# A change to a kernel

A Trainium2 kernel in raw Bass. Each change is traced through the code before it is run; then its result is given, and at the end why.

## The inputs

From the reference program:

~~~python
D_MODEL = 1024
BATCH = 1
SEQ = 1024
DEPTH = 1
MIX_DIM = D_MODEL
RWKV_HEADS = 8
RWKV_HEAD_DIM = 64
RWKV_DIM = RWKV_HEADS * RWKV_HEAD_DIM
LORA_W = 64
LORA_A = 64
LORA_G = 128
DIFF_HEADS = 4
DIFF_HEAD_DIM = 64
DIFF_DIM = DIFF_HEADS * 2 * DIFF_HEAD_DIM
RWKV_COLS = 3 * RWKV_DIM + LORA_W + LORA_A + LORA_G
DIFF_COLS = 3 * DIFF_DIM
IN_COLS = RWKV_COLS + DIFF_COLS
Q_BLOCK = 128
D_FF = 2816
CONV_WIDTH = 3
DECAY_SCALE = math.exp(-0.5)
RWKV_LN_EPS = 64e-5
NORM_EPS = 1e-6
SUBLN_EPS = 1e-5
NEG_INF = -1e30
CHUNK = 64
HEAD_DIM = 64
H_FOX = 8
H_CHK = 8
W_FOX = H_FOX * HEAD_DIM
W_CHK = H_CHK * HEAD_DIM
LEFT_CHUNKS = 8
MAX_REL = 128
N_REL = 2 * MAX_REL + 1
N_BRANCH = 2
D_FF_2 = 4 * D_MODEL
EPS = 1e-6
NEG = -1e30
N_IN = 3 * W_FOX + H_FOX + 3 * W_CHK + N_BRANCH * D_MODEL
SPLITS = tuple(np.cumsum([W_FOX, W_FOX, W_FOX, H_FOX, W_CHK, W_CHK, W_CHK]).tolist())
_drawn_inputs = setup_inputs
def setup_inputs(seed=0):
    out = dict(first_inputs(seed))
    for name, value in second_inputs(seed + 1).items():
        if name != "x":
            out[name + "_2"] = value
    return out
def setup_inputs(seed=0):
    import zlib
    import numpy as np
    out = dict(_drawn_inputs(seed))
    spreads = {}
    factors = {'k_k': 8.0,
     'ln_x_b': 5.452,
     'lambda_q1': 8.0,
     'conv_b': 3.24,
     'norm1_2': 8.0,
     'rel_bias_2': 3.632,
     'norm2_2': 4.076,
     'final_norm_2': 2.673}
    for name, (base, spread) in spreads.items():
        noise = np.random.default_rng([zlib.crc32(name.encode()), seed]).standard_normal(out[name].shape)
        drawn = base * np.exp(spread * noise) if base else spread * noise
        out[name] = __import__('jax').numpy.asarray(drawn.astype(out[name].dtype))
    for name, factor in factors.items():
        out[name] = (out[name] * factor).astype(out[name].dtype)
    return out
~~~

## The kernel

This version passes the check below. Parts that the changes do not touch are left out, as marked.

~~~python
import math
from contextlib import ExitStack
import numpy as np
import concourse.bass as bass
from concourse import mybir
F32 = mybir.dt.float32
F32R = mybir.dt.float32r
ALU = mybir.AluOpType
ACT = mybir.ActivationFunctionType
AX_X = mybir.AxisListType.X
P = 128
T = 1024
# ... lines 13 to 16 left out
RWKV_TILES = 4
RWKV_HEAD = 64
LORA = 64
DIFF_HEADS = 4
# ... lines 21 to 65 left out
class Steps:
    def __init__(self, sem, names):
        self.sem, self.names, self.at = sem, names, 0
        self.index = {name: k for k, name in enumerate(names)}
        assert len(self.index) == len(names)
    def start(self, eng):
        eng.sem_inc(self.sem, len(self.names))
    def done(self, instruction, name):
        assert self.names[self.at % len(self.names)] == name, (name, self.names[self.at % len(self.names)])
        self.at += 1
        instruction.then_inc(self.sem, 1)
    def wait(self, eng, name, j):
        eng.wait_ge(self.sem, j * len(self.names) + (len(self.names) + self.index[name] + 1))
    def wait_last(self, eng, names, j):
        if names:
            self.wait(eng, max(names, key=self.index.get), j)
    def wait_iterations(self, eng, j):
        eng.wait_ge(self.sem, j * len(self.names) + len(self.names))
def build_program(nc, a, out):
    ctx = ExitStack()
    with ctx:
# ... lines 87 to 90 left out
        def sem(name):
            return ctx.enter_context(nc.semaphore(name))
        def dram(name, shape):
            return nc.dram_tensor(name, shape, F32, kind="Internal").ap()
        xh = at("xh", 0, [P, KT, T], F32R)
        xl = at("xl", 32, [P, KT, T], F32R)
# ... lines 97 to 178 left out
        kk = at("kk", 176, [P, T])
        kb = at("kb", 180, [P, T])
# ... lines 181 to 199 left out
        pc = at("pc", 200.75, [P, 2 * TT])
        rk_heads = at("rk_heads", 205.125, [P, RWKV_TILES, 2])
        pc_diag = at("pc_diag", 44, [P, 2 * TT, CHUNK])
        y_mix = at("y_mix", 140, [P, T])
# ... lines 204 to 280 left out
        def split_hi(act, n, s, first=False):
            act.wait_ge(w_loaded[s], 8 * (n - s) + 16)
            if not first:
                act.wait_ge(mm_done, n - 1)
            nc.scalar.activation(wh[:, s, :, :], wraw[:, s, :, :], ACT.Copy).then_inc(w_hi, 1)
        def split_lo(pool, n, s, first=False):
            pool.wait_ge(w_hi, n + 1)
            nc.gpsimd.tensor_tensor(wl[:, s, :, :], wraw[:, s, :, :], wh[:, s, :, :].bitcast(F32),
                                    ALU.subtract).then_inc(w_lo, 1)
        def unit_products(pe, n, s, ready=None, first=False, x=None, before=None):
            hi, lo = x or (xh, xl)
# ... lines 292 to 294 left out
            for kt in range(KT):
# ... lines 296 to 299 left out
                mm = three_products(2 * s, wh[:, s, kt, :], wl[:, s, kt, :], hi[:, kt, :], lo[:, kt, :],
# ... lines 301 to 369 left out
        def prep_act(act, r, q, gain, ready):
            kt, tile = r % KT, src_first[r % 4] if r < KT else src[:, r % 2, :]
            act.wait_ge(ready[0], ready[1])
            nc.scalar.activation(xh[:, kt, :], tile, ACT.Identity, scale=col(gain, kt)).then_inc(x_hi, 1)
            square_act(act, q, tile)
        def prep_dve(dve, r, q, gain, sums=False):
            kt, tile = r % KT, src_first[r % 4] if r < KT else src[:, r % 2, :]
            dve.wait_ge(x_hi, r + 1)
            nc.vector.scalar_tensor_tensor(out=xl[:, kt, :], in0=tile, scalar=col(gain, kt),
                                           in1=xh[:, kt, :].bitcast(F32), op0=ALU.mult, op1=ALU.subtract)\
# ... lines 380 to 391 left out
        def paced_units(pe, n, s, r0, q0, k):
            def products(u, kt):
                t = (s + u) % 2
                return three_products(2 * t, wh[:, t, kt, :], wl[:, t, kt, :], xh[:, kt, :], xl[:, kt, :],
# ... lines 396 to 413 left out
        gl_ready = sem("gl_ready")
        lora_w_ready = sem("lora_w_ready")
        rkv_ready = sem("rkv_ready")
        gate_w_ready = sem("gate_w_ready")
        masks = sem("masks")
        lora_act = sem("lora_act")
        rk_heads_ready = sem("rk_heads_ready")
        NBLK = TT
        SQUARINGS = 5
        UNIT = 6 * KT
        MASKS = 15
        ROWS = [slice(0, CHUNK), slice(CHUNK, P)]
        pre_pe = Steps(sem("pre_pe"), ["d0", "i0", "d1", "i1"])
        pre_norm = Steps(sem("pre_norm"), ["n0", "n1"])
# ... lines 428 to 435 stand in the diff
        sc_act = Steps(sem("sc_act"), ["tA0", "tA1"])
        sc_dve = Steps(sem("sc_dve"), ["SB00", "SB01", "SB10", "SB11", "SN0", "SN1"])
        rw_pe = Steps(sem("rw_pe"), ["M00", "N00", "M01", "N01", "tV0", "tV1", "N10", "N11", "bonus", "M10", "M11", "W10", "W11",
                                     "N20", "N21", "M20", "M21", "W20", "W21", "N30", "N31", "M30", "M31", "W30",
                                     "W31", "N40", "N41", "SK0", "W40", "W41", "SK1", "W50", "W51", "AV0", "AV1",
                                     "tB0", "tB1", "tK0", "tK1", "X00", "X10", "X01", "X11", "KV", "Phi0", "Phi1", "G",
                                     "Psi"] + [f"S{c}" for c in range(1, 9)] + ["YL"] +
                      [f"S{c}" for c in range(9, 15)] + ["YS"])
        rw_act = Steps(sem("rw_act"), ["m00", "n00", "m01", "n01", "tV0", "tV1", "n10", "n11", "bonus", "m10", "m11",
                                       "n20", "n21", "m20", "m21", "n30", "n31", "m30", "m31", "n40", "n41",
                                       "AV0", "AV1", "tB0", "tB1", "tK0", "tK1", "X00", "X10", "X01", "X11"] +
                       [f"S{c}" for c in range(15)])
        rw_dve = Steps(sem("rw_dve"), ["U10", "V11", "U11", "U20", "V21", "U21", "U30", "V31", "U31", "SK00", "SK01",
                                       "U40", "V41", "U41", "SK10", "SK11", "U50", "U51", "Phi0", "Phi1", "G0", "G1",
                                       "Y0", "Y1"])
        rw_pool = Steps(sem("rw_pool"), ["I0", "I1", "pcI", "bv"])
        out_pe = Steps(sem("out_pe"), ["tY0", "tY1", "gate0", "gate1"])
# ... lines 453 to 458 stand in the diff
        def rkv_of(j, k):
            return rkv[:, k, :] if j else rkv0[k][:, :]
        def lora_bank(j, k):
            return 3 + 4 * k if j else k
        def norm_bank(j, h):
            return 2 + 4 * h if j else 4 + h
        def prepare_pe(pe, j, what):
            mm = nc.tensor.matmul
            if what == "lora0" or what == "lora1":
                h = int(what[-1])
                half = slice(h * HALF, (h + 1) * HALF)
                if h == 0:
                    pe.wait_ge(lora_w_ready, 32 * j + 32)
                if h == 0 and j:
                    rw_act.wait(pe, "bonus", j - 1)
                elif h == 1:
# ... lines 475 to 478 left out
                elif h == 1:
                    pre_act.wait(pe, "a0", j)
                pre_pe.done(mm(ps[:, lora_bank(j, 1), :], lora_w[64:128, :], wa[64:128, half], start=True, stop=True), f"i{h}")
            else:
# ... lines 483 to 485 left out
                for h in range(2):
                    pre_norm.done(mm(ps[:, norm_bank(j, h), :], headones[:, :], kk[:, h * HALF:(h + 1) * HALF], start=True,
                                   stop=True), f"n{h}")
        def scores_of_block(pe, j, b):
            if b == 0:
                pre_dve.wait(pe, "Bt", j)
                if j:
                    rw_dve.wait(pe, "G1", j - 1)
            elif b == 4 and j == 0:
# ... lines 495 to 535 left out
        def level_pe(pe, j, l, what):
# ... lines 537 to 543 left out
            elif what == "W":
# ... lines 545 to 578 left out
        def out_bank(j):
            return 3 if j == RWKV_TILES - 1 else 1
        def turn_out_pe(pe, j):
            out_dve.wait(pe, "norm", j)
            for h in range(2):
                for i in range(4):
                    ins = nc.tensor.transpose(ps[:, out_bank(j) + 4 * h, i * P:(i + 1) * P], yb[:, 4 * h + i, :, :],
                                              ident[:, :])
                out_pe.done(ins, f"tY{h}")
        def gate_pe(pe, j):
            pe.wait_ge(gate_w_ready, 16 * j + 16)
            out_act.wait(pe, "ln1", j)
            for h in range(2):
                out_pe.done(nc.tensor.matmul(ps[:, out_bank(j) + 4 * h, :], gate_w[:, :],
                                             gl[:, h * HALF:(h + 1) * HALF], start=True, stop=True), f"gate{h}")
        def out_first(pe, tiles):
            n = U_OUT
# ... lines 596 to 603 stand in the diff
            if kt == 3:
                mm.then_inc(mm_done, 1)
        def x_products_pe(pe, j, hh, g):
            for i in range(4):
                b = 4 * g + i
                for r in range(2):
                    ins = tile64(ps[ROWS[r], 4 * hh + g, i * P:(i + 1) * P], mm_um[ROWS[r], hh, b, 0, :],
                                 mm_av[ROWS[r], b, hh, :, :], start=True, stop=True)
            rw_pe.done(ins, f"X{hh}{g}")
        def local_outputs_pe(pe, j, b):
            for part in range(2):
                for hh in range(2):
                    for r in range(2):
                        left, right = ((mm_sb[ROWS[r], hh, b, 1, :], mm_x[ROWS[r], hh, b, 1, :]) if part == 0 else
                                       (mm_sk[ROWS[r], hh, b, 1, :], v_t[ROWS[r], b, ROWS[hh]]))
# ... lines 619 to 622 left out
        def rwkv_pe(pe, j):
            last = j == RWKV_TILES - 1
# ... lines 625 to 631 left out
            for b in range(NBLK):
                ins = nc.tensor.matmul(ps[:, 3, 2 * b:2 * b + 2], (rkv[:, 0, :] if j else kk)[:, b * P:(b + 1) * P], rk_heads[:, j, :],
# ... lines 634 to 647 left out
            pre_dve.wait(pe, "Kt", j)
# ... lines 649 to 718 left out
            for c in range(1, 15):
# ... lines 720 to 727 left out
                elif not last:
# ... lines 729 to 747 left out
        def prepare_act(act, j, what):
            if what[:4] == "lora":
                h = int(what[-1])
                half = slice(h * HALF, (h + 1) * HALF)
                if h == 0:
                    pre_dve.wait(act, "A", j - 1)
# ... lines 754 to 757 left out
            elif what == "ksq":
                act.wait_ge(rkv_ready, 48 * j + 48)
                pre_dve.wait(act, "Bt", j - 1)
                pre_root.done(fn_act(kk[:, :], rkv_of(j, 1), ACT.Square, scale=col("k_k", j)), "ksq")
            elif what == "root":
                for h in range(2):
                    pre_norm.wait(act, f"n{h}", j)
                    pre_root.done(fn_act(kb[:, h * HALF:(h + 1) * HALF], ps[:, norm_bank(j, h), :], ACT.Sqrt), f"r{h}")
            else:
                pre_dve.wait(act, "pc", j - 1)
# ... lines 768 to 799 left out
        def square_out_act(act, j):
            out_dve.wait(act, "center", j)
            out_act.done(fn_act(y_sq[:, :, :, :], yb[:, :, :, :], ACT.Square), "square")
        def root_out_act(act, j):
            out_dve.wait(act, "var", j)
            out_act.done(fn_act(y_rs[:, :, :], y_rs[:, :, :], ACT.Sqrt, bias=small[:, 1:2], scale=1.0 / CHUNK), "root")
        def ln_act(act, j):
            for h in range(2):
                out_pe.wait(act, f"tY{h}", j)
                out_act.done(fn_act(y_mix[:, h * HALF:(h + 1) * HALF], ps[:, out_bank(j) + 4 * h, :], ACT.Identity,
                                    bias=col("ln_x_b", j), scale=col("ln_x_w", j)), f"ln{h}")
        def hi_act(act, j):
            out_dve.wait(act, "gate1", j)
            out_act.done(fn_act(xh[:, j, :], y_mix[:, :], ACT.Copy), "hi")
        def rwkv_act(act, j):
            last = j == RWKV_TILES - 1
# ... lines 816 to 870 left out
        def prepare_dve(dve, j, what):
            tt, stt = nc.vector.tensor_tensor, nc.vector.scalar_tensor_tensor
            done = pre_dve.done
            k = rkv_of(j, 1)
            if what == "sum":
                pre_act.wait(dve, "w1", j)
                pre_act.wait(dve, "Pi", j - 1)
                pre_sum.done(nc.vector.tensor_tensor_scan(css[:, :], chunk_mask[:, :], sg[:, :], 0.0, ALU.mult, ALU.add), "css")
                pre_sum.wait(dve, "css", j)
                pre_sum.done(tt(sg[:, :], css[:, :], sg[:, :], ALU.subtract), "cp")
            elif what == "clamp":
                pre_root.wait(dve, "r1", j)
                done(nc.vector.tensor_scalar(kb[:, :], kb[:, :], 1e-12, None, ALU.max), "clamp")
                pre_dve.wait(dve, "clamp", j)
            elif what[:2] == "rc":
                part = kb[:, int(what[2]) * (T // 4):(int(what[2]) + 1) * (T // 4)]
                done(nc.vector.reciprocal(part, part), what)
            elif what == "keys":
                pre_dve.wait(dve, "rc3", j)
                pre_norm.wait(dve, "n1", j)
                done(stt(out=kk[:, :], in0=k, scalar=col("k_k", j), in1=kb[:, :], op0=ALU.mult, op1=ALU.mult), "kk")
                pre_dve.wait(dve, "kk", j)
                pre_act.wait(dve, "a1", j)
                done(tt(kb[:, :], kk[:, :], iclr[:, :], ALU.mult), "kb")
            elif what == "mixed":
                pre_dve.wait(dve, "kb", j)
                done(nc.vector.tensor_scalar(iclr[:, :], iclr[:, :], 1.0, col("k_a", j), ALU.subtract, ALU.mult), "ka")
                pre_dve.wait(dve, "ka", j)
                done(stt(out=k, in0=iclr[:, :], scalar=1.0, in1=k, op0=ALU.add, op1=ALU.mult), "km")
            elif what == "decayed":
                pre_act.wait(dve, "Pp", j)
                rw_pe.wait(dve, "SK1", j - 1)
                rw_dve.wait(dve, "G1", j - 1)
                done(stt(out=ar[:, :, 0, :], in0=blocks(kk[:, :]), scalar=-1.0, in1=blocks(sg[:, :]), op0=ALU.mult,
# ... lines 905 to 910 stand in the diff
                done(tt(ktl[:, :], k, dec_inv[:, :], ALU.mult), "Kt")
                rw_pool.wait(dve, "pcI", j - 1)
                done(nc.vector.tensor_copy(pc[:, 0:T // CHUNK], dec[:, CHUNK - 1:T:CHUNK]), "pc")
        def scores_dve(dve, j):
            tt = nc.vector.tensor_tensor
            both = causal2[:, :, :].unsqueeze(1).broadcast_to([P, 4, 2, CHUNK])
            for g in range(2):
                sc_pe.wait(dve, f"SB{g}", j)
                for hh in range(2):
                    bank = ps[:, 4 * hh + 2 * g, :].rearrange("p (b k c) -> p b k c", b=4, k=2)
                    sc_dve.done(tt(mm_sb[:, hh, 4 * g:4 * g + 4, :, :], bank, both, ALU.mult), f"SB{g}{hh}")
        def strict_scores_dve(dve, j):
            sc_pe.wait(dve, "SN", j)
            for hh in range(2):
# ... lines 925 to 949 left out
        def gate_dve(dve, j):
            for h in range(2):
                out_pe.wait(dve, f"gate{h}", j)
                out_act.wait(dve, f"ln{h}", j)
                part = slice(h * HALF, (h + 1) * HALF)
                out_dve.done(nc.vector.tensor_tensor(y_mix[:, part], ps[:, out_bank(j) + 4 * h, :], y_mix[:, part], ALU.mult),
                             f"gate{h}")
        def center_dve(dve, j):
# ... lines 958 to 963 left out
            out_dve.done(tt(yb[:, :, :, :], yb[:, :, :, :],
                            y_mean[:, :, :].unsqueeze(3).broadcast_to([P, NBLK, 2, CHUNK]), ALU.subtract), "center")
# ... lines 966 to 968 left out
        def var_dve(dve, j):
            out_act.wait(dve, "square", j)
            out_dve.done(nc.vector.tensor_reduce(y_rs[:, :, :], y_sq[:, :, :, :], AX_X, ALU.add), "var")
        def scale_dve(dve, j):
            out_act.wait(dve, "root", j)
# ... lines 974 to 978 left out
        def rwkv_dve(dve, j):
            tt = nc.vector.tensor_tensor
            last = j == RWKV_TILES - 1
# ... lines 982 to 986 left out
            if j == 0:
                for s in range(2):
                    dve.wait_ge(stage_stored[s], STAGES1)
                prepare_dve(dve, 0, "ends")
# ... lines 991 to 993 left out
            if not last:
                prepare_dve(dve, j + 1, "sum")
# ... lines 996 to 999 left out
            if not last:
                prepare_dve(dve, j + 1, "clamp")
                prepare_dve(dve, j + 1, "rc0")
            level_dve(dve, j, 5)
            if not last:
                prepare_dve(dve, j + 1, "rc1")
                prepare_dve(dve, j + 1, "rc2")
            if j:
                gate_dve(dve, j - 1)
            if not last:
                prepare_dve(dve, j + 1, "rc3")
                prepare_dve(dve, j + 1, "keys")
            for r in range(2):
                rw_pe.wait(dve, f"Phi{r}", j)
                rw_pool.wait(dve, "pcI", j)
                rw_dve.done(tt(mm_phi[:, r:2 * NBLK:2, :], ps[:, 2 + 4 * r, :].rearrange("p (b c) -> p b c", b=NBLK),
                               pc_diag[:, r:2 * NBLK:2, :], ALU.add), f"Phi{r}")
            rw_pe.wait(dve, "G", j)
            for r in range(2):
# ... lines 1019 to 1026 stand in the diff
            rw_pool.wait(dve, "bv", j)
            for hh in range(2):
                rw_dve.done(tt(yb[:, :, hh, :], ps[:, 1 + 4 * hh, :].rearrange("p (b c) -> p b c", b=NBLK),
                               yb[:, :, hh, :], ALU.add), f"Y{hh}")
            if last:
# ... lines 1032 to 1037 stand in the diff
            rw_pe.wait(pool, "tK1", j - 1)
            pre_dve.wait(pool, "Bt", j)
            pre_pool.done(tt(chunks(bhc), chunks(bt), ends, ALU.mult), "Bh")
            pre_dve.wait(pool, "Kt", j)
            pre_pool.done(tt(chunks(khc), chunks(ktl), ends, ALU.mult), "Kh")
        def prepare_pool(pool, j):
            tt = nc.gpsimd.tensor_tensor
            if j:
# ... lines 1046 to 1052 stand in the diff
            out_pool.done(nc.gpsimd.tensor_tensor(xl[:, j, :], y_mix[:, :], xh[:, j, :].bitcast(F32), ALU.subtract),
                          "lo")
        def rwkv_pool(pool, j):
            tt = nc.gpsimd.tensor_tensor
            rw_pe.wait(pool, "YS", j - 1)
            for hh in range(2):
                sc_dve.wait(pool, f"SB1{hh}", j)
                rw_pool.done(tt(mm_um[:, hh, :, 0, :], mm_sb[:, hh, :, 0, :],
                                head_ident[:, :].unsqueeze(1).broadcast_to([P, NBLK, CHUNK]), ALU.add), f"I{hh}")
            if j == 0:
                for s in range(2):
                    pool.wait_ge(stage_stored[s], STAGES1)
                key_ends_pool(pool, 0)
            pre_dve.wait(pool, "pc", j)
            rw_dve.wait(pool, "Phi1", j - 1)
            rw_pool.done(tt(pc_diag[:, :, :], head_ident[:, :].unsqueeze(1).broadcast_to([P, 2 * NBLK, CHUNK]),
                            pc[:, :].unsqueeze(2).broadcast_to([P, 2 * NBLK, CHUNK]), ALU.mult), "pcI")
            rw_act.wait(pool, "bonus", j)
            out_pe.wait(pool, "tY1", j - 1)
            rw_pool.done(tt(yb[:, :, :, :], v_t[:, :, :].rearrange("p b (h c) -> p b h c", h=2),
                            bonus[:, :, :].unsqueeze(3).broadcast_to([P, NBLK, 2, CHUNK]), ALU.mult), "bv")
            if j:
# ... lines 1075 to 1082 stand in the diff
        lam_pe = sem("lam_pe")
        HEADS1, FIRST1 = DIFF_HEADS, 12
        ORDER1 = [*range(14, 26), 12, 13, 0, 4, 8, 1, 5, 9, 2, 6, 10, 3, 7, 11]
        THREE1 = [[12], [12], [12], [12], [12, 12], [12, 12], [12, 12], [12, 12]]
        LEAD1, TAIL1 = [12, 12], [24, 12, 12, 12, 12, 48]
        BEGIN1 = [6, 6, 6, 6]
        FILL1 = [[[0], [6], [6], [6], *THREE1[4:]], [[6], *THREE1[1:]], [[6], *THREE1[1:]],
                 [[6], *THREE1[1:6], [6, 6], [6, 6]]]
        def groups1(n):
            return range(n // 4 + 1)
        def unit_ends1():
            ends, made = {}, sum(LEAD1)
            for b in range(HEADS1):
                made += BEGIN1[b]
                for n in range(TT):
# ... lines 1098 to 1104 left out
        ENDS1 = unit_ends1()
# ... lines 1106 to 1159 left out
        d1_pe, d1_act, d1_dve = (Steps(sem(name), names)
# ... lines 1161 to 1174 left out
        def stage1_free(eng, u):
            if u == 0:
                eng.wait_ge(src_stored[1], 16 * 4)
            elif u >= 2 and u - 2 < 8:
                eng.wait_ge(hl1_lo, u - 1)
            elif u >= 2:
                eng.wait_ge(stage_stored[u % 2], 16 * ((u - 2 - 8) // 2 + 1))
        def d1_program_pe(pe):
# ... lines 1183 to 1185 left out
            def fill(count):
                for _ in range(count):
                    u, k = divmod(made[0], UNIT)
                    n = FIRST1 + u
# ... lines 1190 to 1195 left out
                    x = (xh, xl, xh)[part]
# ... lines 1197 to 1205 left out
            def scores(b, n):
# ... lines 1207 to 1210 left out
                elif b:
# ... lines 1212 to 1241 left out
            def output(b, n):
# ... lines 1243 to 1248 left out
                elif b:
# ... lines 1250 to 1257 left out
            pe.wait_ge(evac_done, FIRST1)
# ... lines 1259 to 1295 left out
        def d1_program_act(act):
# ... lines 1297 to 1335 left out
            for b in range(HEADS1):
# ... lines 1337 to 1340 left out
                for n in range(TT):
                    if n == 1 and b:
                        root(b - 1)
                    d1_pe.wait(act, f"t{b}{n}0", 0)
                    if n >= 2:
                        d1_pe.wait(act, f"o{b}{n - 2}", 0)
                    elif b:
                        d1_pe.wait(act, f"o{b - 1}{TT - 2 + n}", 0)
                    size = min(n + 1, 4) * P
                    d1_act.done(fn(pt1[:, n % 2, 0:size], ps[:, 4, 0:size], ACT.Copy), f"pt{b}{n}0")
                    if n in (2, 3) and b:
                        output(b - 1, n - 2)
                    if n == 5 and b:
                        store(b - 1)
                    if n + 1 < TT:
                        scale(b, n + 1)
                    if n + 2 < TT:
# ... lines 1358 to 1368 stand in the diff
            output(b, 0)
            output(b, 1)
            act.wait_ge(lora_ready, 16)
            nc.scalar.activation(wa[0:64, :], wa[0:64, :], ACT.Tanh).then_inc(lora_act, 1)
            store(b)
            prepare_act(act, 0, "ksq")
            split_hi(act, IN_TILES - 1, 1)
            prepare_act(act, 0, "root")
            prepare_act(act, 0, "lora0")
            prepare_act(act, 0, "lora1")
            act.wait_ge(gl_ready, 16)
            nc.scalar.activation(gl[:, :], gl[:, :], ACT.Sigmoid).then_inc(lora_act, 1)
            split_hi(act, IN_TILES, 0)
            prepare_act(act, 0, "decays")
        def d1_program_dve(dve):
# ... lines 1384 to 1424 left out
            def low(b, h):
                d1_act.wait(dve, f"ot{b}{h}", 0)
                d1_dve.done(stt(out=ost1_lo[:, h, :], in0=ps[:, 4, :], scalar=small[:, 4:5],
                                in1=ost1[:, h, :].bitcast(F32), op0=ALU.mult, op1=ALU.subtract), f"lo{b}{h}")
            def evac(u):
                dve.wait_ge(mm_done, FIRST1 + u + 1)
                if u == 13:
                    dve.wait_ge(parked1_stored, 32 * HEADS1)
                elif u == 12:
                    d1_pe.wait(dve, f"o{HEADS1 - 1}{TT - 1}", 0)
                elif u:
# ... lines 1436 to 1441 left out
            def shift(count=None):
                for u in shifts[:count]:
                    tile = ORDER1[FIRST1 + u]
                    dve.wait_ge(evac_done, FIRST1 + u + 1)
                    dve.wait_ge(shift_done, 1)
                    if u < 12:
                        nc.vector.tensor_tensor(diff_t[:, :], shifted[:, 0:T], shifted[:, 1:T + 1], ALU.subtract)\
                            .then_inc(shift_done, 1)
                    else:
# ... lines 1451 to 1454 left out
                        nc.vector.tensor_tensor(diff_t[:, 1:T], of[:, 0:T - 1], of[:, 1:T], ALU.subtract)\
# ... lines 1456 to 1466 left out
            for b in range(HEADS1):
# ... lines 1468 to 1472 left out
                for n in range(TT):
# ... lines 1474 to 1491 left out
                    for u in ENDS1.get((b, n), ()):
                        evac(u)
                    if n == TT - 1 and b + 1 < HEADS1:
                        slope(b + 1)
                        maxima(b + 1, 0)
            b = HEADS1 - 1
            output(b, TT - 1)
            shift()
            normed(b)
            low(b, 0)
            low(b, 1)
            evac(11)
            shift()
            for what in ("clamp", "rc0", "rc1", "rc2", "rc3", "sum"):
# ... lines 1506 to 1514 stand in the diff
        def d1_loads(sp, b):
            if b:
                d1_pe.wait(sp, f"s{b - 1}{TT - 1}", 0)
                d1_pe.wait(sp, f"tv{b - 1}1", 0)
            for to, of, m, to_half, of_half in ((qs1, qk1_hi, 0, 0, 0), (qs1, qk1_lo, 0, 1, 0), (qs1, qk1_lo, 1, 0, 1),
                                                (qs1, qk1_hi, 1, 1, 1), (kh1, qk1_hi, 0, 0, 0), (kh1, qk1_hi, 0, 1, 0),
                                                (kh1, qk1_hi, 1, 0, 1), (kh1, qk1_hi, 1, 1, 1)):
                tile = b if to is qs1 else 4 + b
                sp.dma_start(to[ROWS[to_half], m, :].bitcast(F32), of[tile][ROWS[of_half], :]).then_inc(d1_loaded, 16)
            sp.dma_start(kl1[:, :].bitcast(F32), qk1_lo[4 + b]).then_inc(d1_loaded, 16)
            sp.dma_start(vraw1[:, :], proj1[22 + b]).then_inc(d1_loaded, 16)
        def d1_program_sp(sp):
            for b in range(HEADS1 + 1):
                for n in range(TT if b < HEADS1 else 1):
                    if n == 5 and b + 1 < HEADS1:
                        d1_loads(sp, b + 1)
                    if b == HEADS1 - 1 and n == TT - 1:
# ... lines 1532 to 1537 left out
                        for k in (1, 0, 2):
                            sp.dma_start(rkv0[k][:, :], proj1[RWKV_TILES * k]).then_inc(rkv_ready, 16)
                    for u in ENDS1.get((b, n), ()):
                        if u + 3 < 16:
                            load_w(sp, FIRST1 + u + 3, (u + 3) % 2, source1(FIRST1 + u + 3))
                        sp.wait_ge(stage_ready, u + 1)
                        sp.dma_start(proj1[ORDER1[FIRST1 + u]], stage1[:, u % 2, :]).then_inc(stage_stored[u % 2], 16)
        def d1_reload(sp):
            last = RWKV_TILES - 1
# ... lines 1547 to 1550 left out
            pre_dve.wait(sp, "Kt", last)
            for t in range(3):
                load(t, 0, xh)
            rw_pe.wait(sp, "YS", last)
            for t in range(2):
                load(t, 1, xl)
            out_dve.wait(sp, "var", last)
            for t in range(2, 4):
                load(t, 1, xl)
            out_pe.wait(sp, "tY1", last)
            load(3, 0, xh)
# ... lines 1562 to 1603 left out
        def a2_names():
            pe, act, dve = ["tv00", "s00", "tv01", "s01"], ["vt00", "vt01", "ex000", "ex001"], ["mx000", "mx001"]
            for b in range(PAIRS):
# ... lines 1607 to 1611 left out
                for n in range(TT):
# ... lines 1613 to 1620 left out
                    if n == 0 and b:
                        dve.append(f"xl{b - 1}1")
                    for m in range(2):
                        pe += [f"t{b}{n}{m}{g}" for g in groups_of(b, n)]
                        copies = [f"pt{b}{n}{m}{g}" for g in groups_of(b, n)]
                        if m and n == 5:
                            copies.insert(1, f"xl{b}0")
# ... lines 1628 to 1641 left out
            dve.append(f"xl{PAIRS - 1}1")
            return pe, act, dve
        a2_pe, a2_act, a2_dve = (Steps(sem(name), names)
# ... lines 1645 to 1666 left out
        def stage_free(eng, u):
# ... lines 1668 to 1670 left out
            elif of_qk(u - 2):
# ... lines 1672 to 1681 left out
        def a2_program_pe(pe):
# ... lines 1683 to 1685 left out
            def fill(count):
                for _ in range(count):
# ... lines 1688 to 1695 left out
                    x = (xh, xl, xh)[part]
# ... lines 1697 to 1707 left out
            def scores(b, n):
# ... lines 1709 to 1712 left out
                elif b:
# ... lines 1714 to 1744 left out
            def outputs(b, pair):
# ... lines 1746 to 1749 left out
                if pair == 0 and b:
                    a2_dve.wait(pe, f"xl{b - 1}1", 0)
                elif pair == 2:
                    a2_dve.wait(pe, f"xl{b}0", 0)
                for kb in range(old[0], new[-1] + 1):
                    lo = 0 if kb in old else P
                    hi = 2 * P if kb in new else P
                    at_ = pair % 2 * 2 * P
                    for m in range(2):
                        ins = mm(ps[ROWS[m], 5, at_ + lo:at_ + hi], vt2[b % 2][:, kb, ROWS[m]],
                                 pt2[:, pair % 2, kb, m, lo:hi], start=kb == old[0], stop=True, skip_group_check=True)
# ... lines 1761 to 1793 left out
        def a2_program_act(act):
# ... lines 1795 to 1808 left out
            def output(b, h):
# ... lines 1810 to 1813 left out
                else:
                    to = xh[:, b, h * HALF:(h + 1) * HALF]
                a2_act.done(fn(to, ps[:, 5, :], ACT.Copy), f"ot{b}{h}")
            def store(b, h):
# ... lines 1818 to 1820 left out
                a2_dve.wait(act, f"xl{b}{h}", 0)
# ... lines 1822 to 1824 left out
            for b in range(PAIRS):
# ... lines 1826 to 1828 left out
                for n in range(TT):
# ... lines 1830 to 1840 left out
                    for part in range(2):
                        for u in UNIT_ENDS.get((b, n, part), ()):
                            split_hi(act, U_GATES + u + 2, (U_GATES + u) % 2)
# ... lines 1844 to 1870 left out
        def a2_program_dve(dve):
# ... lines 1872 to 1897 left out
            def low(b, h):
                a2_act.wait(dve, f"ot{b}{h}", 0)
                if b < PAIRS - 1:
                    dve.wait_ge(parked_stored[h], 32 * b)
                    lo, hi = ost_lo[:, h, :], ost[:, h, :]
                else:
                    part = slice(h * HALF, (h + 1) * HALF)
                    lo, hi = xl[:, b, part], xh[:, b, part]
                a2_dve.done(nc.vector.tensor_tensor(lo, ps[:, 5, :], hi.bitcast(F32), ALU.subtract), f"xl{b}{h}")
            def gate_lo(u):
# ... lines 1908 to 1910 left out
                nc.vector.tensor_tensor(wl[:, n % 2, :, :], wraw[:, n % 2, :, :], wh[:, n % 2, :, :].bitcast(F32),
                                        ALU.subtract).then_inc(w_lo, 1)
# ... lines 1913 to 1918 left out
            for b in range(PAIRS):
                maxima(b, 1)
                for n in range(TT):
# ... lines 1922 to 1935 left out
                    for u in UNIT_ENDS.get((b, n, 0), ()):
# ... lines 1937 to 1943 left out
                    evicts += UNIT_ENDS.get((b, n, 1), ())
# ... lines 1945 to 1952 left out
                    lows = [u for part in range(2) for u in UNIT_ENDS.get((b, n, part), ())]
# ... lines 1954 to 1982 left out
        def a2_program_sp(sp):
            for b in range(PAIRS):
                for n in range(TT):
# ... lines 1986 to 1989 left out
                    for part in range(2):
                        for u in UNIT_ENDS.get((b, n, part), ()):
# ... lines 1992 to 1996 left out
            for t in range(PAIRS - 1):
                for h in range(2):
                    sp.wait_ge(parked_stored[h], 32 * (t + 1))
                sp.dma_start(xh[:, t, :].bitcast(F32), parked[t, 0]).then_inc(park_loaded[t], 16)
                sp.dma_start(xl[:, t, :].bitcast(F32), parked[t, 1]).then_inc(park_loaded[t], 16)
# ... lines 2002 to 2047 left out
        def post_norm(dve, k, post_gain, r0, q0, pre_gain):
            dve.wait_ge(spread_done, 2 * k + 2)
            post_scale(dve, 0)
            for kt in range(KT):
# ... lines 2052 to 2056 left out
                else:
                    dve.wait_ge(added, KT * (k + 1))
                    dve.wait_ge(x_hi, r0 + kt)
                    nc.vector.tensor_scalar(xh[:, kt, :], src[:, kt % 2, :], col(pre_gain, kt), None, ALU.mult)\
# ... lines 2061 to 2085 left out
        def split_down_lo(pool, d):
            pool.wait_ge(d_hi, d + 1)
            nc.gpsimd.tensor_tensor(dl[:, :, :], draw[:, :, :], dh[:, :, :].bitcast(F32), ALU.subtract)\
# ... lines 2089 to 2093 left out
        def split_last_lo(pool, d):
            pool.wait_ge(d_hi, d + 1)
            nc.gpsimd.tensor_tensor(dl_last[:, :, :], draw[:, :, :], dh_last[:, :, :].bitcast(F32), ALU.subtract)\
# ... lines 2097 to 2102 left out
        def down_products(pe, steps, c, d, par, hi=None, lo=None, behind=False):
            hi, lo = hi or dh, lo or dl
            pe.wait_ge(d_lo, d + 2)
            steps.wait(pe, "l1", c)
            for m in range(KT):
                down_bank_free(pe, d, m, behind)
                if behind and m == KT - 1:
                    mm = half_products(pe, 4 + 2 * (m % 2),
                                       [(hi[:, kt, m * P:(m + 1) * P], lo[:, kt, m * P:(m + 1) * P],
                                         fh[:, par, kt, :], fl[:, par, kt, :]) for kt in range(2)])
                for kt in range(0 if behind and m == KT - 1 else 2):
                    mm = three_products(4 + 2 * (m % 2), hi[:, kt, m * P:(m + 1) * P], lo[:, kt, m * P:(m + 1) * P],
                                        fh[:, par, kt, :], fl[:, par, kt, :], kt == 0, kt == 1)
                mm.then_inc(down_done, 1)
        def token_products(pe, steps, c, d, par, hi=None, lo=None, behind=False):
            hi, lo = hi or dh, lo or dl
            pe.wait_ge(d_lo, d + 2)
            steps.wait(pe, "l1", c)
            for m in range(TT):
                down_bank_free(pe, d, m, behind)
                t = slice(m * P, (m + 1) * P)
                for kt in range(2):
                    mm = three_products(4 + 2 * (m % 2), fh[:, par, kt, t], fl[:, par, kt, t], hi[:, kt, :],
                                        lo[:, kt, :], kt == 0, kt == 1)
                mm.then_inc(down_done, 1)
        def turn_residual(pe, kt):
# ... lines 2129 to 2132 left out
            elif kt == 1:
# ... lines 2134 to 2189 left out
        ff1_act = Steps(sem("ff1_act"), [f"{x}{t}" for t in range(2) for x in ("cg", "cv", "ge", "h")])
        ff1_dve = Steps(sem("ff1_dve"), [f"{x}{t}" for t in range(2) for x in ("ag", "bg", "av", "bv", "m", "l")])
        ff2_act = Steps(sem("ff2_act"), [f"h{t}" for t in range(2)])
        ff2_dve = Steps(sem("ff2_dve"), [f"{x}{t}" for t in range(2) for x in ("r", "l")])
        def ff1_dve_chunk(dve, c, par, d=None, last=None):
            for t in range(2):
# ... lines 2196 to 2232 left out
                ff1_dve.done(nc.vector.tensor_tensor(fl[:, par, t, :], cb[:, 1, :],
                                                     fh[:, par, t, :].bitcast(F32), ALU.subtract), f"l{t}")
# ... lines 2235 to 2237 left out
        def ff1_act_chunk(act, c, par, last=False, begun=False):
            for t in range(2):
                if t and not last:
                    split_down_hi(act, c)
                for r, x in enumerate("gv"):
# ... lines 2243 to 2245 left out
                    if k or not begun:
                        split_hi(act, n + 2, r)
# ... lines 2248 to 2264 left out
        def ff2_dve_chunk(dve, c, par, d=None, last=None):
            for t in range(2):
# ... lines 2267 to 2284 left out
                ff2_dve.done(nc.vector.tensor_tensor(fl[:, par, t, :], cb[:, 1, :],
                                                     fh[:, par, t, :].bitcast(F32), ALU.subtract), f"l{t}")
# ... lines 2287 to 2289 left out
        def ff2_act_chunk(act, c, par, last=False, first=False):
            for t in range(2):
# ... lines 2292 to 2294 left out
                if not last:
                    split_hi(act, n + 2, (U_UP2 + t) % 2)
# ... lines 2297 to 2307 left out
        def _(sp):
# ... lines 2309 to 2316 left out
            for n in range(2, FIRST1 + 3):
# ... lines 2318 to 2322 left out
                if n == FIRST1 + 1:
# ... lines 2324 to 2335 left out
            def rwkv_loads(j):
                if j >= 2:
                    pre_dve.wait(sp, "Kt", j - 1)
                    rw_pe.wait(sp, "bonus", j - 1)
                for k in range(3):
                    sp.dma_start(rkv[:, k, :], proj1[RWKV_TILES * k + j]).then_inc(rkv_ready, 16)
# ... lines 2342 to 2351 left out
            for j in range(1, RWKV_TILES):
# ... lines 2353 to 2357 left out
            gate_weights(RWKV_TILES - 1)
# ... lines 2359 to 2458 left out
        def _(pool):
# ... lines 2460 to 2493 left out
            nc.gpsimd.tensor_tensor(rk_heads[:, :, :],
                                    headones[:, 0:P:CHUNK].unsqueeze(1).broadcast_to([P, RWKV_TILES, 2]),
                                    col("r_k", 0, RWKV_TILES).unsqueeze(2).broadcast_to([P, RWKV_TILES, 2]), ALU.mult)\
# ... lines 2497 to 2506 left out
            for n in range(2, IN_TILES + 1):
                split_lo(pool, n, n % 2)
                c = n - 2
                if c < 8:
                    pool.wait_ge(hl1_hi, c + 1)
                    if c >= 2:
                        pool.wait_ge(lo1_stored[c % 2], 16 * (c // 2))
                    nc.gpsimd.tensor_tensor(ls1[:, c % 2, :], stage1[:, c % 2, :], hs1[:, c % 2, :].bitcast(F32),
                                            ALU.subtract).then_inc(hl1_lo, 1)
            prepare_pool(pool, 0)
            for j in range(RWKV_TILES):
                rwkv_pool(pool, j)
                if j == 0:
                    split_lo(pool, IN_TILES + 1, 1)
            for n in range(U_OUT + 2, U_UP + 2):
                split_lo(pool, n, n % 2)
            pool.wait_ge(x_lo, 16)
            for k in range(2, 6):
# ... lines 2525 to 2535 stand in the diff
                split_lo(pool, U_UP + 4 * (DOWN1 - 1) + k, k % 2)
            split_last_lo(pool, DOWN1 - 1)
            split_lo(pool, U_QKV2 + 1, (U_QKV2 + 1) % 2)
            pool.wait_ge(x_lo, 24)
            nc.gpsimd.memset(fa_ones[:, :], 1.0).then_inc(fa_set, 1)
            pool.wait_ge(rel_loaded, 16)
            nc.gpsimd.memset(rel[:, 0:REL - N_REL + 1], 0.0).then_inc(fa_set, 1)
            nc.gpsimd.memset(rel[:, REL:REL_ROW], 0.0).then_inc(fa_set, 1)
            pool.wait_ge(fa_set, 3)
            first = REL - N_REL + 1
            nc.gpsimd.tensor_scalar(rel[:, 0:first], rel[:, 0:first], rel[:, first:first + 1], None, ALU.add)\
                .then_inc(rel_filled, 1)
            nc.gpsimd.memset(tri[:, :], 0.0).then_inc(tri_made, 1)
            pool.wait_ge(tri_made, 1)
            nc.gpsimd.affine_select(out=tri[:, :], in_=tri[:, :], compare_op=ALU.is_ge, fill=NEG,
                                    base=0, pattern=[[-1, P]], channel_multiplier=1).then_inc(tri_made, 1)
            for u in range(QKV2):
                split_lo(pool, U_QKV2 + 2 + u, (U_QKV2 + u) % 2)
                if of_qk(u):
# ... lines 2555 to 2558 left out
                    nc.gpsimd.tensor_tensor(ls[:, u % 2, :], stage[:, u % 2, :], hs[:, u % 2, :].bitcast(F32),
                                            ALU.subtract).then_inc(hl_lo, 1)
# ... lines 2561 to 2569 left out
        def _(act):
            for steps in (pre_act, pre_root, sc_act, rw_act, out_act, d1_act, a2_act, ff1_act,
# ... lines 2572 to 2578 left out
            split_hi(act, 0, 0, first=True)
            for kt in range(KT):
                s = kt % 2
                if kt == 4:
                    split_hi(act, 1, 1, first=True)
# ... lines 2584 to 2589 left out
            for u in range(FIRST1):
                s = u % 2
                split_hi(act, u + 2, s)
# ... lines 2593 to 2603 left out
            for j in range(RWKV_TILES):
                rwkv_act(act, j)
                if j == 0:
                    split_hi(act, IN_TILES + 1, 1)
            for kt in range(KT):
                n = U_OUT + kt
                if kt < KT - 1:
                    split_hi(act, n + 2, n % 2)
# ... lines 2612 to 2620 left out
            split_hi(act, U_UP + 1, 1)
            post_norm_act(act, 0, 8, 16, "ln_ffn_pre")
            stat_root_act(act, 2)
            split_hi(act, U_UP + 2, 0)
# ... lines 2625 to 2636 left out
            split_hi(act, U_FA + 2, U_FA % 2)
            rstd_copy_act(act, 4)
            split_hi(act, U_QKV2 + 2, U_QKV2 % 2)
# ... lines 2640 to 2648 left out
            for u in range(QKV2):
                k = u % 2
                if u:
                    split_hi(act, U_QKV2 + 2 + u, (U_QKV2 + k) % 2)
# ... lines 2653 to 2663 left out
            for m in range(KT):
# ... lines 2665 to 2668 left out
                split_hi(act, n + 2, n % 2)
                act.wait_ge(merged_done, m + 1)
                nc.scalar.activation(xh2[:, m, :], merged[:, m % 2, :], ACT.Copy).then_inc(m_hi, 1)
            for kt in range(KT):
                n = U_OUT2 + kt
                split_hi(act, n + 2, n % 2)
# ... lines 2675 to 2686 left out
        def _(pe):
# ... lines 2688 to 2695 left out
            for kt in range(KT + 2):
# ... lines 2697 to 2706 left out
                if k >= 0:
# ... lines 2708 to 2711 left out
                    mm = three_products(0, wh[:, 0, k, :], wl[:, 0, k, :], xh[:, k, :], xl[:, k, :], k == 0, k == KT - 1)
# ... lines 2713 to 2715 left out
            for n in range(2, FIRST1):
# ... lines 2717 to 2722 left out
            for j in range(RWKV_TILES):
# ... lines 2724 to 2730 left out
            half_products(pe, 2 * s, [(wh[:, s, kt, :], wl[:, s, kt, :], xh[:, kt, :], xl[:, kt, :])
# ... lines 2732 to 2758 left out
            for m in range(KT):
# ... lines 2760 to 2763 left out
                for kt in range(KT):
                    if m == 0 and kt < PAIRS - 1:
                        pe.wait_ge(park_loaded[kt], 32)
                    elif m == 0:
                        a2_dve.wait(pe, f"xl{PAIRS - 1}1", 0)
                    b = kt // 4
                    mm = three_products(4 * b + 2 * s, wh[:, s, kt, :], wl[:, s, kt, :], xh[:, kt, :], xl[:, kt, :],
# ... lines 2771 to 2802 left out
        def _(dve):
            for steps in (pre_dve, pre_sum, sc_dve, rw_dve, out_dve, d1_dve, a2_dve, ff1_dve,
# ... lines 2805 to 2822 left out
            nc.vector.scalar_tensor_tensor(out=lam_dots[:, 2:3], in0=lam_dots[:, 1:2], scalar=-LAM_INIT,
                                           in1=lam_dots[:, 0:1], op0=ALU.add, op1=ALU.subtract).then_inc(lam_dve, 1)
# ... lines 2825 to 2842 left out
            for u in range(FIRST1):
# ... lines 2844 to 2852 left out
            for j in range(RWKV_TILES):
# ... lines 2854 to 2890 left out
            nc.vector.tensor_tensor(fa[:, :], fa_abs[:, :], cneg[:, :], ALU.subtract).then_inc(fa_dve, 1)
# ... lines 2892 to 2898 left out
            for m in range(KT):
# ... lines 2900 to 2916 left out
                nc.vector.tensor_tensor(xl2[:, m, :], merged[:, m % 2, :], xh2[:, m, :].bitcast(F32),
                                        ALU.subtract).then_inc(m_lo, 1)
# ... lines 2919 to 2962 left out
~~~

## The check

Each version is built for the chip and then run in the instruction-level simulator with its race detector on. The run must end, and the outputs must be finite and agree with the reference within bounds. A version can fail by a data race, a semaphore race, a deadlock, NaN or inf, wrong values, a read of memory that it has not written, or a refusal by the build. The simulator fills memory that was never written with NaN and refuses most reads of bytes that still belong to an earlier tile.

## Change 1, to the kernel above

~~~diff
--- before.py
+++ after.py
@@ -428,8 +428,8 @@
         pre_act = Steps(sem("pre_act"), ["w0", "a0", "w1", "a1", "P", "Pi", "Pp"])
         pre_root = Steps(sem("pre_root"), ["ksq", "r0", "r1"])
         pre_sum = Steps(sem("pre_sum"), ["css", "cp"])
-        pre_dve = Steps(sem("pre_dve"), ["clamp", "rc0", "rc1", "rc2", "rc3", "kk", "kb", "ka", "km",
-                                         "A", "R", "Bt", "Kt", "pc"])
+        pre_dve = Steps(sem("pre_dve"), ["clamp", "rc0", "rc1", "rc2", "rc3", "kk", "kb", "A", "R", "Bt",
+                                         "ka", "km", "Kt", "pc"])
         pre_pool = Steps(sem("pre_pool"), ["Bh", "Kh"])
         pre_z = Steps(sem("pre_z"), ["z"])
         sc_pe = Steps(sem("sc_pe"), ["SB0", "SB1", "SN", "tA0", "tA1"])
@@ -453,6 +453,7 @@
         out_act = Steps(sem("out_act"), ["square", "root", "ln0", "ln1", "hi"])
         out_dve = Steps(sem("out_dve"), ["sum", "mean", "center", "var", "rr", "norm", "gate0", "gate1"])
         out_pool = Steps(sem("out_pool"), ["lo"])
+        last_lo = sem("last_lo")
         block = ctx.enter_context(nc.Block())
         def tile64(to, left, right, **kw):
             return nc.tensor.matmul(to, left, right, **kw)
@@ -596,8 +597,10 @@
             for kt in tiles:
                 if kt == 0:
                     pe.wait_ge(w_lo, n + 1)
-                if kt < RWKV_TILES:
+                if kt < RWKV_TILES - 1:
                     out_pool.wait(pe, "lo", kt)
+                elif kt == RWKV_TILES - 1:
+                    pe.wait_ge(last_lo, 1)
                 else:
                     pe.wait_ge(park1_loaded[kt - RWKV_TILES], 32)
                 mm = three_products(0, wh[:, n % 2, kt, :], wl[:, n % 2, kt, :], xh[:, kt, :], xl[:, kt, :], kt == 0, kt == 3)
@@ -905,6 +908,7 @@
                          op1=ALU.mult), "A")
                 done(tt(ar[:, :, 1, :], blocks(rkv_of(j, 0)), blocks(dec[:, :]), ALU.mult), "R")
                 pre_pool.wait(dve, "Kh", j - 1)
+                pre_dve.wait(dve, "kb", j)
                 done(tt(bt[:, :], kb[:, :], dec_inv[:, :], ALU.mult), "Bt")
             else:
                 pre_dve.wait(dve, "km", j)
@@ -1019,8 +1023,8 @@
                 rw_dve.done(tt(mm_g[:, :, ROWS[r]], ps[:, 4 * r, :].rearrange("p (b c) -> p b c", b=NBLK),
                                ar[:, :, 1, ROWS[r]], ALU.add), f"G{r}")
             if not last:
+                prepare_dve(dve, j + 1, "decayed")
                 prepare_dve(dve, j + 1, "mixed")
-                prepare_dve(dve, j + 1, "decayed")
                 scores_dve(dve, j + 1)
                 prepare_dve(dve, j + 1, "ends")
             rw_pe.wait(dve, "YS", j)
@@ -1032,6 +1036,9 @@
                 center_dve(dve, j)
                 norm_dve(dve, j)
                 gate_dve(dve, j)
+                out_act.wait(dve, "hi", j)
+                nc.vector.tensor_tensor(xl[:, j, :], y_mix[:, :], xh[:, j, :].bitcast(F32), ALU.subtract)\
+                    .then_inc(last_lo, 1)
         def key_ends_pool(pool, j):
             tt = nc.gpsimd.tensor_tensor
             ends = dec[:, CHUNK - 1:T:CHUNK].unsqueeze(2).broadcast_to([P, T // CHUNK, CHUNK])
@@ -1046,7 +1053,7 @@
                 key_ends_pool(pool, j)
                 pre_z.done(tt(rkv[:, 0, :], rkv[:, 0, :], rkv[:, 1, :], ALU.mult), "z")
             else:
-                pre_dve.wait(pool, "Bt", 0)
+                pre_dve.wait(pool, "km", 0)
                 pre_z.done(tt(kk[:, :], rkv_of(0, 0), rkv_of(0, 1), ALU.mult), "z")
         def lo_pool(pool, j):
             out_act.wait(pool, "hi", j)
@@ -1075,8 +1082,6 @@
                 lo_pool(pool, j - 1)
             if j < RWKV_TILES - 1:
                 prepare_pool(pool, j + 1)
-            else:
-                lo_pool(pool, j)
         lam_loaded = sem("lam_loaded")
         lam_dve = sem("lam_dve")
         lam_act = sem("lam_act")
@@ -1358,11 +1363,11 @@
                         exps(b, n + 2)
                     if n:
                         square(b, n - 1)
-                    for u in ENDS1.get((b, n), ()):
-                        split_hi(act, FIRST1 + u + 2, u % 2)
                     if n == TT - 1 and b + 1 < HEADS1:
                         values(b + 1)
                         exps(b + 1, 0)
+                    for u in ENDS1.get((b, n), ()):
+                        split_hi(act, FIRST1 + u + 2, u % 2)
             b = HEADS1 - 1
             square(b, TT - 1)
             root(b)
@@ -1506,9 +1511,9 @@
                 prepare_dve(dve, 0, what)
             evac(12)
             prepare_dve(dve, 0, "keys")
-            prepare_dve(dve, 0, "mixed")
             prepare_dve(dve, 0, "decayed")
             evac(13)
+            prepare_dve(dve, 0, "mixed")
             scores_dve(dve, 0)
             strict_scores_dve(dve, 0)
             shift()
@@ -2525,11 +2530,12 @@
                 if k == 4:
                     for kt in range(KT):
                         nc.gpsimd.memset(y[:, kt, :], 0.0).then_inc(y_zero, 1)
+                if k == 5:
                     split_down_lo(pool, 0)
                 split_lo(pool, U_UP + k, k % 2)
             with pool.Fori(1, DOWN1 - 1) as c:
                 for k in range(2, 6):
-                    if k == 4:
+                    if k == 5:
                         split_down_lo(pool, c)
                     split_lo(pool, U_UP + 4 * c + k, k % 2)
             for k in range(2, 6):
~~~

### Trace

1. Hunks, in order.
 - `pre_dve` names: `A, R, Bt` now stand before `ka, km`. Indices become kk 5, kb 6, A 7, R 8, Bt 9, ka 10, km 11; Kt 12 and pc 13 keep theirs.
 - New semaphore `last_lo`.
 - `out_first`: for kt 3 the PE waits `last_lo >= 1`, not `out_pool` "lo".
 - `decayed`: a wait on "kb" before `Bt`.
 - `rwkv_dve`: `decayed` before `mixed`.
 - `rwkv_dve`, last tile: DVE computes `xl[:, 3, :]`.
 - `prepare_pool(0)`: waits "km", not "Bt".
 - `rwkv_pool`: last `lo_pool` removed.
 - `d1_program_act`: `split_hi` follows `values`/`exps` at n = 7.
 - `d1_program_dve`: `mixed` after `evac(13)`.
 - Pool feed-forward: `split_down_lo` moves from before the k=4 split to before the k=5 split.

2. Does the trace order match `Steps.done`? For j=0: clamp, rc0..rc3, `keys` (kk, kb), `decayed` (A, R, Bt), `mixed` (ka, km), then `ends` (Kt, pc) in `rwkv_dve(0)`. For j+1: clamp to rc3, keys, decayed, mixed, ends. Both equal the new list, so the assertion holds.

3. Operands on DVE. A reads `kk`; `keys` waited "kk" before issuing kb. Bt reads `kb`, whose write is the instruction kb. The old path reached "kb" through `mixed`; the new `pre_dve.wait(dve, "kb", j)` replaces it. ka reads `iclr`: "a1" was waited in `keys`, and `mixed` waits "kb". km overwrites `k`, which kk read; that instruction finished before kb issued. Kt waits "km". All same-engine dependencies have a semaphore; by the Trainium skill's Vector engine page the DRAIN does not make a same-engine read after write safe.

4. Who used A or Bt as a sign that ka and km were over? `prepare_act` lora waits `pre_dve` "A", j-1, and ACT then refills `iclr` (a0, a1). Old A = 9 exceeded km = 8; now A = 7 is below ka = 10. Can ACT overwrite `iclr` while ka or km of the previous tile still uses it? PE's `lora0` for j waits `rw_act` "bonus", j-1, and ACT needs that product for its output. The bonus matmul reads `kk` at j=0, or `rkv[:, 0, :]` otherwise, both written by `z`. For tile 0, z waits `pre_dve` "km". For tiles 1 and 2, `prepare_pool` runs `key_ends_pool` first, whose Kt wait precedes z, and Kt waits km. So km(j-1) → z → PE bonus → ACT bonus → lora0 → ACT a0. The PE wait on `pre_z` and the ACT wait on d0/i0 are in left-out lines, but the data those instructions read cannot be had earlier. The suspicion closes through the changed "km" wait.

5. The other Bt users. `ksq` rewrites `kk`; its DVE readers A and kb precede Bt. z(0) also writes `kk`, and PE's bonus reads it; the old Bt wait on both sides did not order that pair either, so its order comes from the bonus chain in left-out ACT lines, unchanged. `root` rewrites `kb` after `ksq`, hence after Bt. PE scores read only `ar` and `bt` after Bt; Bh reads `bt` and `dec`. z(0) must see k after km, and "km" gives this; with Bt = 9 it would have read early. `rkv_loads` waits Kt and bonus, above every reader.

6. Can j=0 lock? DVE: decayed(0), evac(13), mixed. evac(13) waits `mm_done` 26, thus unit 25, whose `wl` pool splits in `range(2, 27)` before `prepare_pool(0)` begins waiting for km. `decayed` already stood before `evac(13)`, so its wait on "Pp" is no new edge. Pool waits longer for km, but no earlier PE unit needs z. Whether evac(13)'s destination overlaps `iclr` is decided by left-out placements; no printed line says it does.

7. Steady state: decayed(j+1) waits SK1(j), G1(j), Kh(j), Pp(j+1). Nothing among these waits for km(j+1), so mixed coming later forms no cycle. `ktl` is written after decayed's Kh(j) wait, as needed.

8. The last low part. DVE: gate1(3), wait `out_act` "hi" 3, subtract into `xl[:, 3, :]`. ACT `hi_act` waits gate1(3), already incremented by an earlier DVE instruction, so no cycle. That wait covers both `y_mix` and `xh[:, 3, :]`. Is the destination free? `xl` starts at 32 KiB, so tile 3 is 44..48 KiB, exactly `pc_diag` (16*64*4 = 4096 bytes). Pool's pcI(3) was waited before Phi; Phi0 and Phi1 read it on DVE, and their results go through PE to "YS", waited by DVE before Y0. Closed. `d1_reload` loads `xl` for parked tiles, used by `out_first` at kt 4 and above. The operands are SBUF, equal shape, both starting at partition 0; `low` in a2 uses the same form on `xl`.

9. Who still needs "lo" 3? The printed waits on `out_pool` are only `out_first`, where kt 0..2 use lo(0..2), issued by `lo_pool(j - 1)` for j = 1..3. kt 3 uses `last_lo`, incremented once. A wait in a left-out line, perhaps guarding reuse of `y_mix` at 140, would hang; none is printed. Pool runs ahead into `split_lo(U_OUT + 2)`, held by `w_hi`, whose ACT split waits `mm_done`.

10. ACT reorder at n = 7. Counting products: LEAD 24 + BEGIN 6 = 30; fills 0+6+6+6+4*24 = 114, total 144 = 3*48. Head 1 adds 6+138 = 144, giving 288; head 2 gives 432. So units 2, 5 and 8 end at (b,7). ACT now waits for tv and s of b+1 before splitting unit u+2. Could PE need that split first? PE would have to finish unit u+1, 48 products, before the first scores of b+1; only BEGIN1's 6 are near, and u+1 is already split. SP's `load_w(u + 3)` uses the slot of u+1. DVE `evac(u)` precedes `maxima(b + 1, 0)` and does not wait for split u+2. No cycle. `split_hi` belongs to no Steps list, and its `mm_done` wait still guards `wh`.

11. Feed-forward. ACT chunk: splits 4c+2, 4c+3, `split_down_hi(c)`, 4c+4, 4c+5. Pool now: 4c+2, 4c+3, 4c+4, down, 4c+5. Split 4c+4 needs `mm_done` 4c+3 relative to U_UP, i.e. unit 4c+2 finished. `down_products` waits both `d_lo` and "l1" of chunk c; l1 needs unit 4c+3, so PE cannot need d_lo(c) before unit 4c+2. `d_hi` waits are thresholds and remain met. SP's order between loading `draw` of c+1 and weights 4c+4 is left out; if the draw load came first it would lock, but nothing printed shows it. `y_zero` memsets stay at k=4. `split_last_lo` is untouched.

12. Weighing. The riskiest new access is ACT's refill of `iclr` behind a wait on A that no longer covers ka and km; z's wait on "km" (tile 0) and Kt (later tiles), through "bonus", orders it. The new `xl[:, 3, :]` write over `pc_diag` is ordered by YS and "hi". What remains is possible hangs in unprinted waits (lo 3, SP's draw load), for which the printed lines give no evidence. The forecast is a pass.

Verdict before the run: it passes the check (chance of passing: 82 in 100).

### Result

The version passed the check. It also gave the right result on a Trainium2 chip.

## Why change 1 passed

A near version failed with a data race:

~~~text
RaceCondition: Single-core race (core 0)
READ(kb_124) without proper synchronization with prior op WRITE(kb_124) which is DVE instruction #380, but this READ is only synchronized with DVE instructions through #379.
Prior Instruction I-18872 : DVE TensorTensor wait:S[pre_act]>=11 out=[dt.float32@kb_124_set:[[1024, 128], [1, 1024]]] in=[dt.float32@kk_123_set:[[1024, 128], [1, 1024]], dt.float32@iclr_119_set:[[1024, 128], [1, 1024]]] op=AluOpType.mult  update:S[pre_dve]++1
[cut]
~~~

From that version to this one:

~~~diff
--- before.py
+++ after.py
@@ -909,4 +909,5 @@
                 done(tt(ar[:, :, 1, :], blocks(rkv_of(j, 0)), blocks(dec[:, :]), ALU.mult), "R")
                 pre_pool.wait(dve, "Kh", j - 1)
+                pre_dve.wait(dve, "kb", j)
                 done(tt(bt[:, :], kb[:, :], dec_inv[:, :], ALU.mult), "Bt")
             else:
~~~

The place most open to breaking is the pair kb and `Bt` on the Vector engine. `keys` ends with `done(tt(kb[:, :], kk[:, :], iclr[:, :], ALU.mult), "kb")`. Before the change, for tile 0 `mixed` ran next and its `pre_dve.wait(dve, "kb", j)` covered the later `Bt`. With `decayed` first, for tile 0 only A and R stand between that write and `tt(bt[:, :], kb[:, :], dec_inv[:, :], ALU.mult)`. The added `pre_dve.wait(dve, "kb", j)` in front of `Bt` restores the order.

The near version lacks just that line. Its message names the write of kb with `wait:S[pre_act]>=11`, which is the wait on "a1" for j = 0 (7 + 3 + 1), and says the read is synchronized only through #379, while the write is #380. The message cuts off the reader; `Bt` is the likely one, since the added wait guards it.

The rule is in the Vector engine page: the DRAIN does not make a same-engine read after write safe. That page also measured that one intervening operation removed the stale read, so harm on the chip in the near version, with A and R between, is unclear and not run. The checker demands the wait.

The other dependencies that lost cover are iclr and k: z of tile 0 now waits for "km", and later tiles reach z through "Kt".

The trace in hindsight. The forecast was right. Step 3 decided it: it found that `mixed` used to supply the "kb" wait and that the new line replaces it, which is what the near version's race confirms. Step 4 followed the refill of `iclr` through z and "bonus" and closed the second risk. Recounted: kb 6, A 7, Bt 9, km 11; 144 products for each of heads 0 to 2 (head 0 with the LEAD), three units of 48; `xl` tile 3 at 44 to 48 KiB.

Steps 4, 5, 6, 9, 10 and 11 rested partly on left-out lines. The pass settles for the checker the doubts named in 6, 9 and 11: where `evac(13)` writes, an unprinted wait on "lo" 3, and the order of SP's `draw` load. The given chip run had the right result.

To carry over. When Vector engine blocks are reordered, list each wait that a moved block supplied to later instructions on the same queue and check that every such read still has in front of it a wait that covers its writer, or an explicit drain. Do the same for other engines that used a step's place in the counter as a sign that earlier steps were over.
